# A change to a kernel

A Trainium2 kernel in raw Bass. Each change is traced through the code before it is run; then its result is given, and at the end why.

## The inputs

From the reference program:

~~~python
D_MODEL = 1024
BATCH = 1
SEQ = 512
DEPTH = 1
DEC_BATCH = 8
DEC_SEQ = 16
PAST_LEN = 128
CHUNK = 64
Q_BLOCK = 128
N_MIXERS = 2
SB_HEADS = 16
SB_HEAD_DIM = D_MODEL // SB_HEADS
RW_HEAD_DIM = 64
RW_HEADS = D_MODEL // RW_HEAD_DIM
DECAY_LORA = 64
AAA_LORA = 64
GATE_LORA = 160
N_EXPERTS = 16
N_GROUPS = 4
EXPERTS_PER_GROUP = N_EXPERTS // N_GROUPS
TOP_K = 2
D_EXPERT = 512
NORM_EPS = 1e-6
LNX_EPS = 64e-5
kernel_name = 'hybrid_stickbreak_rwkv7_grouped_moe_stream_step'
_drawn_inputs = setup_inputs
def setup_inputs(seed: int = 0) -> dict:
    key = jax.random.key(seed)
    ks = iter(jax.random.split(key, 48))
    f32 = jnp.float32
    nrm = lambda shape, scale: jax.random.normal(next(ks), shape, f32) * scale
    D = D_MODEL
    return {
        'x_prompt': nrm((BATCH, SEQ, D), 1.0),
        'x_sample': nrm((DEC_BATCH, DEC_SEQ, D), 1.0),
        'cache_sb_k': nrm((DEC_BATCH, PAST_LEN, SB_HEADS, SB_HEAD_DIM), 1.0),
        'cache_sb_v': nrm((DEC_BATCH, PAST_LEN, SB_HEADS, SB_HEAD_DIM), 1.0),
        'state_rw_wkv': nrm((DEC_BATCH, RW_HEADS, RW_HEAD_DIM, RW_HEAD_DIM), 0.5),
        'state_rw_shift': nrm((DEC_BATCH, 1, D), 1.0),
        'c_prompt': nrm((BATCH, D), 1.0),
        'c_sample': nrm((DEC_BATCH, D), 1.0),
        'ada_w': nrm((DEPTH, D, 6 * D), 0.5 * D ** -0.5),
        'ada_b': nrm((DEPTH, 6 * D), 0.02),
        'norm_mix_g': 1.0 + nrm((DEPTH, D), 0.02),
        'norm_ffn_g': 1.0 + nrm((DEPTH, D), 0.02),
        'final_norm_g': 1.0 + nrm((D,), 0.02),
        'sb_w_qkv': nrm((D, 3 * D), D ** -0.5),
        'sb_w_o': nrm((D, D), D ** -0.5),
        'rw_mu': jax.random.uniform(next(ks), (6, D), f32, 0.0, 1.0),
        'rw_w_r': nrm((D, D), D ** -0.5),
        'rw_w_k': nrm((D, D), D ** -0.5),
        'rw_w_v': nrm((D, D), D ** -0.5),
        'rw_w0': jax.random.uniform(next(ks), (D,), f32, -5.0, 0.0),
        'rw_w1': nrm((D, DECAY_LORA), D ** -0.5),
        'rw_w2': nrm((DECAY_LORA, D), 0.5 * DECAY_LORA ** -0.5),
        'rw_a0': nrm((D,), 0.3),
        'rw_a1': nrm((D, AAA_LORA), D ** -0.5),
        'rw_a2': nrm((AAA_LORA, D), 0.5 * AAA_LORA ** -0.5),
        'rw_g1': nrm((D, GATE_LORA), D ** -0.5),
        'rw_g2': nrm((GATE_LORA, D), GATE_LORA ** -0.5),
        'rw_k_k': 0.85 + nrm((D,), 0.02),
        'rw_k_a': 1.0 + nrm((D,), 0.02),
        'rw_r_k': nrm((RW_HEADS, RW_HEAD_DIM), 0.1),
        'rw_lnx_g': 1.0 + nrm((D,), 0.02),
        'rw_lnx_b': nrm((D,), 0.02),
        'rw_w_o': nrm((D, D), D ** -0.5),
        'router_w': nrm((D, N_EXPERTS), D ** -0.5),
        'router_bias': nrm((N_EXPERTS,), 0.01),
        'exp_w_gate': nrm((DEPTH, N_EXPERTS, D, D_EXPERT), D ** -0.5),
        'exp_w_up': nrm((DEPTH, N_EXPERTS, D, D_EXPERT), D ** -0.5),
        'exp_w_down': nrm((DEPTH, N_EXPERTS, D_EXPERT, D), D_EXPERT ** -0.5),
    }
def setup_inputs(seed=0):
    import zlib
    import numpy as np
    out = dict(_drawn_inputs(seed))
    spreads = {}
    factors = {'norm_mix_g': 3.01, 'final_norm_g': 2.883}
    for name, (base, spread) in spreads.items():
        noise = np.random.default_rng([zlib.crc32(name.encode()), seed]).standard_normal(out[name].shape)
        drawn = base * np.exp(spread * noise) if base else spread * noise
        out[name] = __import__('jax').numpy.asarray(drawn.astype(out[name].dtype))
    for name, factor in factors.items():
        out[name] = (out[name] * factor).astype(out[name].dtype)
    return out
~~~

## The kernel

This version passes the check below. Parts that the changes do not touch are left out, as marked.

~~~python
from contextlib import ExitStack
import concourse.bass as bass
from concourse import mybir
F32 = mybir.dt.float32
I32 = mybir.dt.int32
BF16 = mybir.dt.bfloat16
F32R = mybir.dt.float32r
ALU = mybir.AluOpType
ACT = mybir.ActivationFunctionType
AX_X = mybir.AxisListType.X
P = 128
D = 1024
KD = D // P
SEQ = 512
NS = 8
SS = 16
NSAM = NS * SS
PAST = 128
TOK = SEQ + NSAM
NT = TOK // P
NTP = SEQ // P
NC = 1 + NS
H = 16
HD = 64
NPAIR = H // 2
CW = 32
NG4 = P // CW
ADW = 512
BIAS_ROW = CW - 1
NE = 16
NGRP = 4
EPG = NE // NGRP
FE = 512
# ... lines 34 to 39 left out
def build(nc, io, ctx):
    def sb(name, shape, dt=F32, c=ctx):
        return c.enter_context(nc.sbuf_tensor(name, shape, dt))
    def next_place():
        return -(-nc.sbuf_base // 32) * 32
    def sem(name):
        return ctx.enter_context(nc.semaphore(name))
    x_tok = sb("x_tok", [P, NT, D])
    h_T_at = next_place()
    h_T = sb("h_T", [P, KD, TOK])
    ident = sb("ident", [P, P])
# ... lines 51 to 58 left out
    rstd = sb("rstd", [P, NT])
# ... lines 60 to 122 left out
    MAX_SLOTS = NE + 2 * TOK // P - 1
    exp_w = sb("exp_w", [P, 2, 3 * 4096])
    gate2 = sb("gate2", [P, 2, D])
    std2 = sb("std2", [P, NT])
# ... lines 127 to 138 left out
    cmp4 = sb("cmp4", [P, NT * NGRP, EPG, EPG])
    g_score = sb("g_score", [P, NT, NGRP])
    g_rank = sb("g_rank", [P, NT, NGRP])
    tok1 = sb("tok1", [P, NT])
    row_f = sb("row_f", [P, NT, 2])
    row_i = sb("row_i", [P, NT, 2], I32)
    gates12 = sb("gates12", [P, NT, 2])
    slot_iota = sb("slot_iota", [P, MAX_SLOTS + 1], I32)
# ... lines 147 to 152 stand in the diff
    slot_end = sb("slot_end", [P, NE])
    base = sb("base", [P, NE])
    ended = sb("ended", [P, MAX_SLOTS + 1, NE])
    TAB_E, TAB_N = 0, MAX_SLOTS + 1
    TAB_F = TAB_N + 1
    TAB_G = TAB_F + MAX_SLOTS + 1
    TAB_W = TAB_G + MAX_SLOTS + 1
    TAB_L = TAB_W + MAX_SLOTS + 1
    TAB = TAB_L + 1
    slot_f = sb("slot_f", [P, TAB])
    slot_tab = sb("slot_tab", [P, TAB], I32)
    fetch_w = sb("fetch_w", [P, NE - 1])
    sq_tmp = sb("sq_tmp", [P, D])
    tmp = sb("tmp", [P, D])
    phase_r = ExitStack()
    h2_tok = sb("h2_tok", [P, NT, D], c=phase_r)
    gate1 = sb("gate1", [P, 2, D], c=phase_r)
    shift2 = sb("shift2", [P, 2, D], c=phase_r)
    scale2 = sb("scale2", [P, 2, D], c=phase_r)
    phase_r.close()
    x_slot = sb("x_slot", [P, D])
    x_slotT_hi = sb("x_slotT_hi", [P, KD, P], F32R)
    x_slotT_lo = sb("x_slotT_lo", [P, KD, P], F32R)
    sig = sb("sig", [P, FE])
    hid = sb("hid", [P, FE])
    hidT = sb("hidT", [P, KF, P])
    y_slot = sb("y_slot", [P, D])
# ... lines 180 to 189 stand in the diff
    slots_in = nc.dram_tensor("slots_in", [ZIN * (NPAIR - 1) * P, D], F32, kind="Internal").ap()
    slots_out = nc.dram_tensor("slots_out", [(NE + 1 + ZOUT * (NPAIR - 1)) * P, D], F32, kind="Internal").ap()
    slots_in_z = slots_in.rearrange("(p n) (a c) -> p (n a) c", p=P, a=2)
    slots_out_z = slots_out[NE * P:, :].rearrange("(p n) (a c) -> p (n a) c", p=P, a=2)
    def zero_rows(n):
        return zeros[:, :].unsqueeze(1).to_broadcast([P, 2 * n, D // 2])
    z = ctx.enter_context(nc.psum_tensor("z", [P, ZC], F32))
    fill_ps = ctx.enter_context(nc.psum_tensor("fill_ps", [P, 2, 512], F32))
    def zb(b, a=0, e=512):
        return z[:, 512 * b + a:512 * b + e]
    def blocks_of(buf, first, step, n):
        lo = first - first % step
        return buf[:, lo:lo + step * n].rearrange("p (n c) -> p n c", c=step)[:, :, first % step:first % step + P]
    def two_of(buf, first, step):
        return bass.AP(tensor=buf, offset=first, ap=[[ZC, P], [step, 2], [1, P]])
# ... lines 205 to 225 left out
    y_stored = sem("y_stored")
# ... lines 227 to 268 left out
    rows_loaded = sem("rows_loaded")
    exp_loaded = [sem(f"{c}_loaded") for c in ("gate", "up", "down")]
    x_slot_loaded = sem("x_slot_loaded")
    second_loaded = sem("second_loaded")
    y_slot_stored = sem("y_slot_stored")
# ... lines 274 to 276 left out
    gathered = [sem(f"gathered{t}") for t in range(NT)]
# ... lines 278 to 292 left out
    std3_ready = sem("std3_ready")
    h2_ready = sem("h2_ready")
# ... lines 295 to 307 left out
    lo_ready = sem("lo_ready")
    unit_used = sem("unit_used")
    x_hi_ready = sem("x_hi_ready")
    x_slotT_mm = sem("x_slotT_mm")
    x_slotT_kept = sem("x_slotT_kept")
    gate_sig = sem("gate_sig")
    sig_step = sem("sig_step")
    hid_ready = sem("hid_ready")
    hidT_mm = sem("hidT_mm")
# ... lines 317 to 327 stand in the diff
        sp.dma_start(mod_rows[BIAS_ROW:BIAS_ROW + 1, :, :].rearrange("p a n -> p (a n)"),
                     io["ada_b"][0:1, 2 * D:6 * D]).then_inc(bias_loaded, 16)
        sp.wait_ge(o_ready, NPAIR)
        sp.wait_ge(kv_stored, 64 * NPAIR)
        sp.dma_start(g_ffn[:, :], io["norm_ffn_g"].to_broadcast([P, D])).then_inc(rows_loaded, 16)
        sp.wait_ge(consts_b, 12)
        sp.dma_start(router_w[:, :, 0:NE], io["router_w"].rearrange("(k p) e -> p k e", p=P)).then_inc(rows_loaded, 16)
        sp.dma_start(router_b[:, :], io["router_bias"].unsqueeze(0).to_broadcast([P, NE])).then_inc(rows_loaded, 16)
# ... lines 336 to 340 left out
        sp.dma_start(x_slot[:, :], slots_in[0:P, :]).then_inc(x_slot_loaded, 16)
        sp.dma_start(y_slot[:, :], slots_in[P:2 * P, :]).then_inc(second_loaded, 16)
        load_expert(sp, 2, 0, 0, None)
        for i in range(2):
            sp.wait_ge(exp_loaded[i], 16)
            load_expert(sp, i, 1, 1, None)
        sp.wait_ge(x_slotT_mm, 1)
        sp.dma_start(x_slot[:, :], slots_in[2 * P:3 * P, :]).then_inc(x_slot_loaded, 16)
        sp.wait_ge(exp_loaded[2], 16)
# ... lines 350 to 357 left out
        def fetch_over(i, j, fetch, cond):
            sp.wait_ge(exp_loaded[i], 16 * (j + 2))
            sp.nop(nofuse=True)
            load_expert(sp, i, fetch, fetch % 2, cond)
        def load_slot(j):
            sp.wait_ge(x_slotT_mm, j)
            sp.nop(nofuse=True)
            sp.dma_start(x_slot[:, :], slots_in[bass.ds(j * P, P), :]).then_inc(x_slot_loaded, 16)
        def store_slot(j):
            sp.wait_ge(y_slot_kept, j + 2)
            sp.nop(nofuse=True)
            sp.dma_start(slots_out[bass.ds(j * P, P), :], y_slot[:, :]).then_inc(y_slot_stored, 16)
        first = next_of(0)
        sp.wait_ge(lo_ready, RING)
        fetch_over(0, 0, *first)
        sp.wait_ge(lo_ready, 2 * RING)
        fetch_over(1, 0, *first)
        with sp.Fori(1, m + 1) as j:
            before, now = next_of(j - 1), next_of(j)
            sp.wait_ge(lo_ready, (2 * RING) * j + RING)
            fetch_over(0, j, *now)
            load_slot(j + 2)
            sp.wait_ge(lo_ready, (2 * RING) * (j + 1))
            fetch_over(1, j, *now)
            sp.wait_ge(down_ready, j)
            sp.nop(nofuse=True)
# ... lines 384 to 400 stand in the diff
        dst = exp_w[:, bass.ds(b, 1), i * 4096:(i + 1) * 4096].rearrange("p b (k f) -> p b k f", f=(FE, FE, D)[i])
        src = io[("exp_w_gate", "exp_w_up", "exp_w_down")[i]][0].rearrange("e (k p) f -> p e k f", p=P)
        sp.dma_start(dst, src[:, bass.ds(e, 1)], **more).then_inc(exp_loaded[i], 16)
    def raw_unit(b, u):
        return exp_w[:, bass.ds(b, 1), u * UK * FE:(u + 1) * UK * FE]
    def hi_unit(act, b, u):
        act.activation(w_hi[:, u % RING, :].unsqueeze(1), raw_unit(b, u), ACT.Copy).then_inc(hi_ready, 1)
    def lo_unit(dve, b, u):
        dve.tensor_tensor(w_lo[:, u % RING, :].unsqueeze(1), raw_unit(b, u), w_hi[:, u % RING, :].bitcast(F32).unsqueeze(1),
                          ALU.subtract).then_inc(lo_ready, 1)
    def slot_expert(eng, j):
        return eng.value_load(slot_tab[0:1, bass.ds(j, 1)], min_val=0, max_val=NE - 1)
    def slot_fetched(eng, j):
        return eng.value_load(slot_tab[0:1, bass.ds(j + TAB_W, 1)], min_val=16, max_val=16 * (MAX_SLOTS + 2))
    def phase_b_pool(pool):
# ... lines 416 to 421 left out
        pool.memset(cmp4[:, :, :, :], 0.0).then_inc(consts_b, 1)
        pool.iota(slot_iota[:, :], pattern=[[1, MAX_SLOTS + 1]], base=0, channel_multiplier=0).then_inc(consts_b, 1)
        pool.wait_ge(consts_b, 7)
        pool.affine_select(out=before_b[:, :], in_=before_b[:, :], compare_op=ALU.is_gt, fill=0.0, base=0,
                           pattern=[[1, P]], channel_multiplier=-1).then_inc(consts_b, 1)
        for g in range(NG4):
# ... lines 428 to 433 stand in the diff
            for r in range(2):
                pool.indirect_dma_start(out=slots_in[:, :], out_offset=bass.IndirectOffsetOnAxis(ap=row_i[:, t, r:r + 1], axis=0),
# ... lines 436 to 452 stand in the diff
        act.activation(dst, dst, ACT.Sqrt, scale=1.0 / D, bias=eps1[:, 0:1]).then_inc(done, 1)
    def phase_b_act(act):
        for r, dst in ((1, gate1), (3, shift2)):
            act.wait_ge(rows_mm, r + 1)
            act.activation(dst[:, 1, :], pair_ps(r), ACT.Copy).then_inc(rows_kept_act, 1)
        for k in range(NPAIR):
# ... lines 459 to 462 left out
            act.activation(wo_hi[:, k, :], w_o[:, k, D // 2:D], ACT.Copy).then_inc(wo_hi_ready, 1)
        for t in range(NT + 3):
# ... lines 465 to 467 left out
            if t >= 3:
# ... lines 469 to 472 left out
                act.activation(logits_T[:, :], fill_ps[:, 1, 0:P], ACT.Copy).then_inc(route_kept, 1)
# ... lines 474 to 477 left out
        act.wait_ge(exp_loaded[0], 16)
# ... lines 479 to 483 left out
        act.activation(zero_a[:, :], eps1[:, :], ACT.Sigmoid).then_inc(table_set, 1)
        act.wait_ge(table_set, 2)
        act.activation(zero_a[:, :], eps1[:, :], ACT.Copy).then_inc(y_slot_kept, 1)
        act.wait_ge(y_slot_kept, 1)
        def this_up(j):
            b = slot_expert(act, j) % 2
            act.wait_ge(exp_loaded[1], slot_fetched(act, j))
            for u in range(RING):
                act.wait_ge(unit_used, (2 * RING) * j + u + 1)
                hi_unit(act, b, RING + u)
            act.wait_ge(unit_used, (2 * RING) * j + RING)
            act.activation(sig[:, :], zb(0), ACT.Sigmoid).then_inc(gate_sig, 1)
        def next_gate(j):
            b = slot_expert(act, j + 1) % 2
            act.wait_ge(exp_loaded[0], slot_fetched(act, j + 1))
            for u in range(RING):
                act.wait_ge(unit_used, (2 * RING) * j + RING + u + 1)
                hi_unit(act, b, u)
        def keep_y(j):
# ... lines 503 to 508 stand in the diff
            act.wait_ge(table_set, j + 1)
            act.activation(zero_a[:, :], eps1[:, :], ACT.Sigmoid).then_inc(table_set, 1)
            this_up(j)
            next_gate(j)
# ... lines 513 to 528 stand in the diff
        dve.tensor_tensor(wo_lo[:, k, cols], w_o[:, k, cols], wo_hi[:, k, :].bitcast(F32),
                          ALU.subtract).then_inc(wo_lo_ready, 1)
    def keep_rows(dve, rs):
        for r in rs:
            kind, part = r // 2, r % 2
            dve.wait_ge(rows_mm, r + 1)
            if kind == 2:
                dve.wait_ge(rows_loaded, 48)
                dve.scalar_tensor_tensor(out=scale2[:, part, :], in0=pair_ps(r), scalar=1.0, in1=g_ffn[:, :],
                                         op0=ALU.add, op1=ALU.mult).then_inc(rows_kept, 1)
            else:
                dst = {0: gate1, 1: shift2, 3: gate2}[kind]
                dve.tensor_copy(dst[:, part, :], pair_ps(r)).then_inc(rows_kept, 1)
    def add_projected(dve, q):
        c, t = divmod(q, NT)
        cols = slice(c * D // 2, (c + 1) * D // 2)
# ... lines 545 to 550 left out
        dve.tensor_tensor(tmp[:, cols], zb(q % 4), gate1[:, t // NTP, cols], ALU.mult).then_inc(proj_kept, 1)
        dve.wait_ge(proj_kept, q + 1)
        dve.tensor_tensor(x_tok[:, t, cols], x_tok[:, t, cols], tmp[:, cols], ALU.add).then_inc(proj_added, 1)
    def phase_b_dve(dve):
        n_step = [0]
        def step(ins):
            n_step[0] += 1
            ins.then_inc(route_step, 1)
            dve.wait_ge(route_step, n_step[0])
# ... lines 560 to 566 left out
        for t in range(NT + 2):
            if t < NT:
                add_projected(dve, NT + t)
            if 1 <= t <= NT:
# ... lines 571 to 576 left out
                dve.tensor_tensor(h2_tok[:, u, :], h2_tok[:, u, :], shift2[:, part, :], ALU.add).then_inc(h2_ready, 1)
# ... lines 578 to 582 left out
        dve.wait_ge(rows_loaded, 48)
# ... lines 584 to 630 left out
        dve.tensor_copy(row_i[:, :, :], row_f[:, :, :]).then_inc(rows_known, 1)
# ... lines 632 to 644 left out
        step(dve.tensor_copy(slot_f[:, TAB_L:TAB], slot_end[:, NE - 2:NE - 1]))
        step(dve.tensor_reduce(slot_f[:, TAB_W:TAB_L], ended[:, :, 0:NE - 1], AX_X, ALU.add))
        step(dve.tensor_scalar(slot_f[:, TAB_W:TAB_L], slot_f[:, TAB_W:TAB_L], 16.0, None, ALU.add))
        dve.tensor_copy(slot_tab[:, :], slot_f[:, :]).then_inc(slots_known, 1)
        for r, src in ((0, sel), (1, rows)):
            step(dve.tensor_tensor(r_tmp[:, :, :], src[:, :, :], row_f[:, :, r:r + 1].to_broadcast([P, NT, NE]), ALU.is_equal))
            step(dve.tensor_tensor(r_tmp[:, :, :], r_tmp[:, :, :], s_e[:, :, :], ALU.mult))
            step(dve.tensor_reduce(gates12[:, :, r], r_tmp[:, :, :], AX_X, ALU.add))
        dve.wait_ge(slots_known, 1)
        m = dve.value_load(slot_tab[0:1, TAB_N:TAB_N + 1], min_val=NE - 2, max_val=MAX_SLOTS - 2)
        def keep_slotT(j):
            dve.wait_ge(x_slotT_mm, j + 1)
            rows_T = z[:, 2048:3072].rearrange("p (k c) -> p k c", c=P)
            dve.tensor_copy(x_slotT_hi[:, :, :], rows_T).then_inc(x_hi_ready, 1)
# ... lines 659 to 667 stand in the diff
            lo_unit(dve, 0, u)
        dve.wait_ge(scattered, 16 * 2 * NT)
        dve.tensor_copy(zero_f[:, :], eps1[:, :]).then_inc(hid_ready, 1)
        keep_slotT(0)
        def rest_of_up(j, us=range(RING)):
            b = slot_expert(dve, j) % 2
            for u in us:
                dve.wait_ge(hi_ready, (2 * RING) * j + RING + u + 1)
                lo_unit(dve, b, RING + u)
        def keep_hidT(j):
            dve.wait_ge(hidT_mm, j + 1)
            dve.tensor_copy(hidT[:, :, :], fill_ps[:, 0, :].rearrange("p (k c) -> p k c", c=P)).then_inc(hidT_kept, 1)
        def gate_by_sig(j):
            dve.wait_ge(gate_sig, j + 1)
            dve.tensor_tensor(sig[:, :], sig[:, :], zb(0), ALU.mult).then_inc(sig_step, 1)
        def keep_hid(j):
            dve.wait_ge(sig_step, j + 1)
            dve.wait_ge(unit_used, (2 * RING) * (j + 1))
            dve.tensor_tensor(hid[:, :], sig[:, :], zb(1), ALU.mult).then_inc(hid_ready, 1)
        def gated(j):
            gate_by_sig(j)
            b = slot_expert(dve, j + 1) % 2
            for u in range(RING):
                if u == RING // 2:
                    keep_hid(j)
                    keep_slotT(j + 1)
                dve.wait_ge(hi_ready, (2 * RING) * (j + 1) + u + 1)
                lo_unit(dve, b, u)
        rest_of_up(0)
        gated(0)
        with dve.Fori(1, m + 1) as j:
# ... lines 699 to 731 stand in the diff
        def spread(r):
            kind, part = r // 2, r % 2
            for c in range(2):
                j, out = 2 * kind + c, pair_ps(r)[:, 512 * c:512 * c + 512]
                if kind < 3:
                    pe.wait_ge(rows_lo_ready, j + 1)
                    acc(out, sel_tok_r[:, part, :], rows_hi[:, j, :], start=True)
                    mm = acc(out, sel_tok_r[:, part, :], rows_lo[:, j, :], stop=True)
                else:
                    mm = acc(out, sel_tok_r[:, part, :].bitcast(F32), mod_rows[:, j, :], start=True, stop=True)
# ... lines 742 to 770 left out
        def turn_h2(u):
            pe.wait_ge(h2_ready, u + 1)
# ... lines 773 to 809 left out
        for t in range(NT + 1):
            for u in range(min(t, NT - 1) + 1):
                mm = acc(fill_ps[:, 1, NE * t:NE * (t + 1)], before_b[:, :] if u == t else ones_b[:, :],
                         chosen_b[:, u, :], start=(t == 0), stop=(u == min(t, NT - 1)))
        mm.then_inc(places_mm, 1)
        def turn_slot(src):
# ... lines 816 to 822 stand in the diff
        def half_in(j, i, us=range(RING)):
            for u in us:
                pe.wait_ge(lo_ready, (2 * RING) * j + i * RING + u + 1)
                for k in range(UK * u, UK * (u + 1)):
                    cols = slice((k - UK * u) * FE, (k - UK * u + 1) * FE)
                    acc(zb(i), x_slotT_hi[:, k, :], w_hi[:, u, cols], start=(k == 0))
                    acc(zb(i), x_slotT_hi[:, k, :], w_lo[:, u, cols])
                    mm = acc(zb(i), x_slotT_lo[:, k, :], w_hi[:, u, cols], stop=(k == KD - 1))
                mm.then_inc(unit_used, 1)
        def turn_hid(j):
            pe.wait_ge(hid_ready, j + 2)
            for k in range(KF):
                mm = pe.transpose(fill_ps[:, 0, k * P:(k + 1) * P], hid[:, k * P:(k + 1) * P], ident[:, :])
# ... lines 836 to 839 left out
        def out(j):
            b = slot_expert(pe, j) % 2
            pe.wait_ge(exp_loaded[2], slot_fetched(pe, j))
            pe.wait_ge(y_slot_kept, j + 1)
            pe.wait_ge(hidT_kept, j + 1)
# ... lines 845 to 849 left out
            mm.then_inc(down_ready, 1)
        pe.wait_ge(x_slotT_kept, 1)
        pe.wait_ge(hid_ready, 1)
        half_in(0, 0)
        pe.wait_ge(second_loaded, 16)
        turn_slot(y_slot)
        half_in(0, 1)
        with pe.Fori(1, m + 1) as j:
            pe.wait_ge(x_slotT_kept, j + 1)
            pe.wait_ge(hid_ready, j + 1)
            half_in(j, 0)
            turn_hid(j - 1)
            next_slot(j)
            half_in(j, 1)
# ... lines 864 to 891 stand in the diff
    def _(sp):
        sp.dma_start(c_rows[0:1, :], io["c_prompt"]).then_inc(c_loaded, 16)
        sp.dma_start(c_rows[1:NC, :], io["c_sample"]).then_inc(c_loaded, 16)
        sp.dma_start(in_rows[0:6 * KD, :], io["ada_b"].rearrange("o (k p) -> (o k) p", p=P)).then_inc(c_loaded, 16)
        sp.dma_start(in_rows[6 * KD:7 * KD, :], io["norm_mix_g"].rearrange("o (k p) -> (o k) p", p=P)).then_inc(c_loaded, 16)
        sp.dma_start(in_rows[7 * KD:8 * KD, :], io["norm_ffn_g"].rearrange("o (k p) -> (o k) p", p=P)).then_inc(c_loaded, 16)
        sp.dma_start(x_tok[:, 0:NTP, :], xp_v).then_inc(x_loaded, 16)
        sp.dma_start(x_tok[:, NTP, :], xs_v).then_inc(x_loaded, 16)
        for j in range(4):
            sp.dma_start(ada_w[:, j] if j < 3 else ada_w3[:, :, :], ada_v[:, :, j * ADW:(j + 1) * ADW]).then_inc(ada_loaded[j], 16)
        def load_pair(p, first):
            if not first:
                sp.wait_ge(fill_ready, (p - 1) * FILLS + 4)
            for c in range(3):
                sp.dma_start(w_pair[:, c], qkv_v[:, :, bass.ds(p * P + c * D, P)]).then_inc(wqkv_loaded[c], 16)
            if not first:
                sp.wait_ge(fill_ready, (p - 1) * FILLS + 6)
            sp.dma_start(past_k[:, :, :], ck_v[:, :, bass.ds(p * P, P)]).then_inc(past_k_loaded, 16)
        def store_pair(p):
            sp.wait_ge(fill_kept, (p + 1) * FILLS)
            c = bass.ds(p * P, P)
            sp.dma_start(kp_v[:, :, c], k_tok[:, 0:NTP, :]).then_inc(kv_stored, 16)
            sp.dma_start(vp_v[:, :, c], v_tok[:, 0:NTP, :]).then_inc(kv_stored, 16)
            sp.dma_start(ks_v[:, c], k_tok[:, NTP, :]).then_inc(kv_stored, 16)
            sp.dma_start(vs_v[:, c], v_tok[:, NTP, :]).then_inc(kv_stored, 16)
# ... lines 917 to 920 left out
        sp.dma_start(slots_out_z[:, 0:2, :], zero_rows(1)).then_inc(y_slot_stored, 16)
        load_pair(1, False)
        def serve_pair(p, more):
            sp.dma_start(slots_in_z[:, bass.ds(p * 2 * ZIN, 2 * ZIN), :], zero_rows(ZIN)).then_inc(zeros_stored, 16)
            sp.dma_start(slots_out_z[:, bass.ds(p * 2 * ZOUT + 2, 2 * ZOUT), :], zero_rows(ZOUT)).then_inc(zeros_stored, 16)
# ... lines 926 to 929 left out
            sp.dma_start(past_v[:, :, :], cv_v[:, :, bass.ds((p + 1) * P, P)]).then_inc(past_v_loaded, 16)
            sp.wait_ge(ada_mm, p + 5)
            sp.dma_start(ada_w[:, 0], ada_v[:, :, bass.ds((p + 5) * ADW, ADW)]).then_inc(ada_loaded[0], 16)
# ... lines 933 to 940 left out
    def _(pool):
        pool.memset(ident[:, :], 0.0).then_inc(consts_set, 1)
# ... lines 943 to 950 left out
        pool.affine_select(out=ident[:, :], in_=ident[:, :], compare_op=ALU.not_equal, fill=1.0, base=0,
                           pattern=[[-1, P]], channel_multiplier=1).then_inc(consts_set, 1)
        pool.affine_select(out=ntri[:, :], in_=ntri[:, :], compare_op=ALU.is_ge, fill=0.0, base=0,
                           pattern=[[-1, P]], channel_multiplier=1).then_inc(consts_set, 1)
        for g in range(NG4):
            pool.wait_ge(consts_set, 10 + 3 * g)
            pool.affine_select(out=sum_sel[:, :], in_=sum_sel[:, :], compare_op=ALU.not_equal, fill=1.0,
                               base=-CW * g, pattern=[[-1, NC]], channel_multiplier=1).then_inc(consts_set, 1)
            pool.affine_select(out=sel_tok[:, 0, :], in_=sel_tok[:, 0, :], compare_op=ALU.not_equal, fill=1.0,
                               base=-CW * g, pattern=[[0, P]], channel_multiplier=1).then_inc(consts_set, 1)
            pool.affine_select(out=sel_tok[:, 1, :], in_=sel_tok[:, 1, :], compare_op=ALU.not_equal, fill=1.0,
                               base=-CW * g - 1, pattern=[[-1, NS], [0, SS]],
                               channel_multiplier=1).then_inc(consts_set, 1)
        pool.wait_ge(consts_set, 10 + 3 * NG4)
        pool.affine_select(out=sel_tok[:, :, :], in_=sel_tok[:, :, :], compare_op=ALU.not_equal, fill=1.0,
                           base=-BIAS_ROW, pattern=[[0, 2], [0, P]], channel_multiplier=1).then_inc(consts_set, 1)
        def causal(buf, half):
            for first, step, n in (((0, 512, 3), (1408, 512, 1)), ((1536, 384, 2), (2048, 256, 4)))[half]:
                v = buf[:, first:first + P] if n == 1 else blocks_of(buf, first, step, n)
                last = pool.affine_select(out=v, in_=v, compare_op=ALU.is_gt, fill=0.0, base=0,
                                          pattern=[[0, n], [1, P]] if n > 1 else [[1, P]], channel_multiplier=-1)
            return last
        def mask(buf, ready, done, p):
            pool.wait_ge(ready, 2 * p + 1)
            pool.nop(nofuse=True)
            causal(buf, 0).then_inc(done, 1)
            pool.wait_ge(ready, 2 * p + 2)
            pool.nop(nofuse=True)
            causal(buf, 1).then_inc(done, 1)
            pool.wait_ge(done, 3 * p + 2)
            pool.nop(nofuse=True)
            v = blocks_of(buf, SELF, 512, 2).rearrange("p a (s q) -> p a s q", s=NS)
            pool.affine_select(out=v, in_=v, compare_op=ALU.is_ge, fill=0.0, base=0,
                               pattern=[[0, 2], [-SS, NS], [0, SS]], channel_multiplier=1).then_inc(done, 1)
# ... lines 985 to 989 left out
    def _(act):
        act.wait_ge(c_loaded, 80)
        act.activation(c_tmp[0:NC, :], c_rows[0:NC, :], ACT.Sigmoid).then_inc(silu_sig, 1)
        act.wait_ge(x_loaded, 32)
        for t in range(NT):
            act.activation(x_sq, x_tok[:, t, :], ACT.Square, accum_out=rstd[:, t:t + 1]).then_inc(sq_ready, 1)
            act.wait_ge(sq_ready, t + 1)
        act.wait_ge(consts_set, 8)
        act.activation(rstd[:, :], rstd[:, :], ACT.Sqrt, scale=1.0 / D, bias=eps1[:, 0:1]).then_inc(std_ready, 1)
        for t in range(NT):
            act.wait_ge(rstd_ready, 1)
            act.activation(xs[t], x_tok[:, t, :], ACT.Copy, scale=rstd[:, t:t + 1]).then_inc(xs_ready, 1)
        def split_w(p, cs=range(3)):
            for c in cs:
                act.wait_ge(wqkv_loaded[c], 16 * (p + 1))
                act.activation(wp_hi[:, c], w_pair[:, c], ACT.Copy).then_inc(wp_hi_ready, 1)
        act.wait_ge(ada_mm, 3)
        split_w(0, [0])
        for k in range(KD):
            act.wait_ge(hT_ready, k + 1)
            act.activation(h_hi[:, k, 0:SEQ], h_T[:, k, 0:SEQ], ACT.Copy).then_inc(h_hi_ready, 1)
        split_w(0, [1, 2])
        act.wait_ge(hT_ready, KD + 2 * KD)
        act.activation(h_hi[:, :, SEQ:TOK], h_T[:, :, SEQ:TOK], ACT.Copy).then_inc(h_hi_ready, 1)
        split_w(1)
        def attend(p, split, last=False):
# ... lines 1016 to 1022 left out
            for i, a in enumerate(halves):
                act.wait_ge(sp_masked, 3 * p + (1, 3)[i])
                act.activation(sp_hi[:, a], ew_sp[:, a], ACT.Copy).then_inc(sp_hi_ready, 1)
            act.activation(sums_hi[:, :, 0:P], blocks_of(ew_sp, 2048, 512, 2), ACT.Copy).then_inc(sums_hi_ready, 1)
            act.wait_ge(sums_ready, 3 * p + 3)
            act.activation(sums_hi[:, :, P:4 * P], sp_sums[:, :, P:4 * P], ACT.Copy).then_inc(sums_hi_ready, 1)
            if last:
                act.wait_ge(fill_ready, NPAIR * FILLS)
                act.wait_ge(o_kept, NPAIR - 1)
                for k in range(NPAIR - 2):
                    act.activation(o_hi[:, k, :], o_T[:, k, :], ACT.Copy).then_inc(o_hi_ready, 1)
# ... lines 1034 to 1036 left out
            if last:
                act.wait_ge(wo_loaded, 16)
                act.wait_ge(ada_mm, 4 + NPAIR)
                for k in range(NPAIR):
                    act.activation(wo_hi[:, k, :], w_o[:, k, 0:D // 2], ACT.Copy).then_inc(wo_hi_ready, 1)
                act.wait_ge(bias_loaded, 16)
                for j in range(6):
                    act.activation(rows_hi[:, j, :], mod_rows[:, j, :], ACT.Copy).then_inc(rows_hi_ready, 1)
            act.wait_ge(o_ready, p + 1)
            act.activation(o_T[:, bass.ds(p, 1), 0:SEQ], zb(0).unsqueeze(1), ACT.Copy)
            act.activation(o_T[:, bass.ds(p, 1), SEQ:TOK], zb(1, 0, P).unsqueeze(1), ACT.Copy).then_inc(o_kept, 1)
            if split:
                split_w(p + 2)
            if last:
                for k in (NPAIR - 2, NPAIR - 1):
                    act.wait_ge(o_kept, k + 2)
                    act.activation(o_hi[:, k, :], o_T[:, k, :], ACT.Copy).then_inc(o_hi_ready, 1)
# ... lines 1054 to 1059 left out
    def _(dve):
        dve.wait_ge(silu_sig, 1)
        dve.tensor_tensor(c_rows[0:NC, :], c_rows[0:NC, :], c_tmp[0:NC, :], ALU.mult).then_inc(silu_ready, 1)
# ... lines 1063 to 1071 left out
        dve.reciprocal(rstd[:, :], rstd[:, :]).then_inc(rstd_ready, 1)
# ... lines 1073 to 1076 left out
        dve.tensor_tensor(mod_T[:, :, :], fill_ps[:, 0, 0:2 * KD * NC].rearrange("p (k c) -> p k c", c=NC),
                          ada_bT[:, 0:2 * KD].unsqueeze(2).to_broadcast([P, 2 * KD, NC]), ALU.add).then_inc(small_dve, 1)
# ... lines 1079 to 1221 left out
    def _(pe):
# ... lines 1223 to 1260 left out
        def project(p, f, first=False):
# ... lines 1262 to 1294 left out
        def acc(out, lhsT, rhs, start=False, stop=False):
            return pe.matmul(out, lhsT, rhs, start=start, stop=stop, skip_group_check=True)
        def acc(out, lhsT, rhs, start=False, stop=False):
            return pe.matmul(out, lhsT, rhs, start=start, stop=stop, skip_group_check=True)
# ... lines 1299 to 1379 left out
        project(0, 0, first=True)
# ... lines 1381 to 1411 left out
~~~

## The check

Each version is built for the chip and then run in the instruction-level simulator with its race detector on. The run must end, and the outputs must be finite and agree with the reference within bounds. A version can fail by a data race, a semaphore race, a deadlock, NaN or inf, wrong values, a read of memory that it has not written, or a refusal by the build. The simulator fills memory that was never written with NaN and refuses most reads of bytes that still belong to an earlier tile.

## Change 1, to the kernel above

~~~diff
--- before.py
+++ after.py
@@ -147,6 +147,7 @@
     iota_f = sb("iota_f", [P, MAX_SLOTS + 1])
     limits = sb("limits", [P, NT])
     count = sb("count", [P, NE])
+    over_at = next_place()
     over = sb("over", [P, NE, NT])
     n_slots = sb("n_slots", [P, NE])
     ones_e = sb("ones_e", [P, NE])
@@ -180,10 +181,24 @@
     RING = 4
     UK = KD // RING
     w_lo = sb("w_lo", [P, RING, UK * FE], F32R)
-    gate_diag = sb("gate_diag", [P, NT, 2, P])
+    last_pick = sb("last_pick", [P, NT, P])
+    last_pick_T = sb("last_pick_T", [P, NT * P])
+    lane = sb("lane", [P, P], I32)
+    lane_f = sb("lane_f", [P, P])
+    y_last = x_slot
+    fetch_i = nc.alloc_sbuf_tensor_at("fetch_i", [P, NT, 2], I32, offset=over_at, align_bytes=32)
+    small = cmp4[:, :, :, :].rearrange("p a b c -> p (a b c)")
+    limit = small[:, 0:3]
+    within = small[:, 8:8 + 2 * NT].rearrange("p (t r) -> p t r", r=2)
+    fetch_f = small[:, 24:24 + 2 * NT].rearrange("p (t r) -> p t r", r=2)
+    last_gate = small[:, 40:40 + NT]
+    last_at = small[:, 48:48 + NT]
+    moved = small[:, 56:56 + NT]
     w_hi = nc.alloc_sbuf_tensor_at("w_hi", [P, RING, UK * FE], F32R, offset=h_T_at, align_bytes=32)
-    y_rows = exp_w[:, 0, 0:NT * 2 * D].rearrange("p (t r n) -> p t r n", r=2, n=D)
-    g_fin = exp_w[:, 1, 4096:4096 + D]
+    early_y = exp_w[:, 0, 0:NT * D].rearrange("p (t n) -> p t n", n=D)
+    late_y = exp_w[:, 0, NT * D:2 * NT * D].rearrange("p (t n) -> p t n", n=D)
+    g_fin = exp_w[:, 0, 2 * NT * D:2 * NT * D + D]
+    TILES = (NT - 1,) + tuple(range(NT - 1))
     g_ffn = tmp
     ZIN = -(-(MAX_SLOTS + 1) // (NPAIR - 1))
     ZOUT = -(-(MAX_SLOTS - NE - 1) // (NPAIR - 1))
@@ -317,11 +332,21 @@
     hidT_kept = sem("hidT_kept")
     down_ready = sem("down_ready")
     y_slot_kept = sem("y_slot_kept")
-    first_gathered = sem("first_gathered")
-    mixed = sem("mixed")
-    mix_kept = sem("mix_kept")
-    x2_ready = sem("x2_ready")
-    x2_last_ready = sem("x2_last_ready")
+    early_gathered = [sem(f"early_gathered{t}") for t in range(NT)]
+    lane_set = sem("lane_set")
+    fetch_known = sem("fetch_known")
+    pick_ready = sem("pick_ready")
+    pick_turned = sem("pick_turned")
+    pick_kept = sem("pick_kept")
+    early_step = sem("early_step")
+    x_added = sem("x_added")
+    late_step = sem("late_step")
+    all_but_last = sem("all_but_last")
+    last_y_kept = sem("last_y_kept")
+    last_y_plain = sem("last_y_plain")
+    last_mm = sem("last_mm")
+    sample_step = sem("sample_step")
+    final_step = sem("final_step")
     y_ready = sem("y_ready")
     def phase_b_sync(sp):
         sp.wait_ge(ada_kept, 4 + NPAIR)
@@ -384,17 +409,17 @@
             fetch_over(2, j - 1, *before)
             store_slot(j - 1)
         store_slot(m)
-        store_slot(m + 1)
         sp.wait_ge(x_slot_loaded, 16 * (m + 2))
         sp.nop(nofuse=True)
         for i, count in enumerate((m + 3, m + 3, m + 2)):
             sp.wait_ge(exp_loaded[i], 16 * count)
             sp.nop(nofuse=True)
+        sp.wait_ge(down_ready, m + 1)
         sp.dma_start(g_fin, io["final_norm_g"].unsqueeze(0).to_broadcast([P, D])).then_inc(rows_loaded, 16)
-        for t in range(NT):
-            sp.wait_ge(y_ready, t + 1)
+        for i, t in enumerate(TILES):
+            sp.wait_ge(y_ready, i + 1)
             dst = yp_v[:, t, :] if t < NTP else ys_v
-            sp.dma_start(dst, y_rows[:, t, 0, :]).then_inc(y_stored, 16)
+            sp.dma_start(dst, early_y[:, t, :]).then_inc(y_stored, 16)
         sp.wait_ge(y_stored, 16 * NT)
     def load_expert(sp, i, e, b, cond):
         more = {} if cond is None else {"cond": cond}
@@ -428,6 +453,8 @@
             pool.wait_ge(consts_b, 8 + g)
             pool.affine_select(out=expert_sel[:, :], in_=expert_sel[:, :], compare_op=ALU.not_equal, fill=1.0,
                                base=-CW * g, pattern=[[-1, NE]], channel_multiplier=1).then_inc(consts_b, 1)
+        pool.wait_ge(h2_ready, NT)
+        pool.iota(lane[:, :], pattern=[[1, P]], base=0, channel_multiplier=0).then_inc(lane_set, 1)
         pool.wait_ge(zeros_stored, 32 * (NPAIR - 1))
         pool.wait_ge(rows_known, 1)
         for t in range(NT):
@@ -436,17 +463,26 @@
                                         in_=h2_tok[:, t, :], in_offset=None).then_inc(scattered, 16)
         pool.wait_ge(slots_known, 1)
         m = pool.value_load(slot_tab[0:1, TAB_N:TAB_N + 1], min_val=NE - 2, max_val=MAX_SLOTS - 2)
-        before_last = pool.value_load(slot_tab[0:1, TAB_L:TAB], min_val=NE - 1, max_val=MAX_SLOTS - 1)
-        for r, slots in ((0, before_last), (1, m + 2)):
-            pool.wait_ge(y_slot_stored, slots * 16 + 16)
+        pool.wait_ge(fetch_known, 1)
+        for i in range(2):
+            pool.wait_ge(exp_loaded[i], 16 * (m + 3))
             pool.nop(nofuse=True)
-            for t in range(NT):
-                pool.indirect_dma_start(out=y_rows[:, t, r, :], out_offset=None, in_=slots_out[:, :],
-                                        in_offset=bass.IndirectOffsetOnAxis(ap=row_i[:, t, r:r + 1], axis=0)
-                                        ).then_inc(gathered[t] if r else first_gathered, 16)
-        for t in range(NT - 1):
-            pool.wait_ge(mix_kept, t + 1)
-            pool.tensor_tensor(x_tok[:, t, :], x_tok[:, t, :], y_rows[:, t, 0, :], ALU.add).then_inc(x2_ready, 1)
+        pool.wait_ge(lo_ready, (2 * RING) * (m + 1))
+        pool.nop(nofuse=True)
+        pool.wait_ge(y_slot_stored, 16 * (m + 1))
+        pool.nop(nofuse=True)
+        for t in TILES:
+            pool.indirect_dma_start(out=early_y[:, t, :], out_offset=None, in_=slots_out[:, :],
+                                    in_offset=bass.IndirectOffsetOnAxis(ap=fetch_i[:, t, 0:1], axis=0)
+                                    ).then_inc(early_gathered[t], 16)
+        pool.wait_ge(exp_loaded[2], 16 * (m + 2))
+        pool.nop(nofuse=True)
+        pool.wait_ge(y_slot_stored, 16 * (m + 2))
+        pool.nop(nofuse=True)
+        for t in TILES:
+            pool.indirect_dma_start(out=late_y[:, t, :], out_offset=None, in_=slots_out[:, :],
+                                    in_offset=bass.IndirectOffsetOnAxis(ap=fetch_i[:, t, 1:2], axis=0)
+                                    ).then_inc(gathered[t], 16)
     def rms(act, src, dst, done, count):
         act.activation(sq_tmp[:, :], src, ACT.Square, accum_out=dst).then_inc(sq_ready, 1)
         act.wait_ge(sq_ready, count)
@@ -503,6 +539,8 @@
             act.wait_ge(down_ready, j + 1)
             act.wait_ge(y_slot_stored, 16 * (j + 1))
             act.activation(y_slot[:, :], z[:, 1024:2048], ACT.Copy).then_inc(y_slot_kept, 1)
+        act.wait_ge(pick_turned, 1)
+        act.activation(last_pick_T[:, :], z[:, 2048:2048 + NT * P], ACT.Copy).then_inc(pick_kept, 1)
         this_up(0)
         next_gate(0)
         with act.Fori(1, m + 1) as j:
@@ -513,16 +551,26 @@
             keep_y(j - 1)
         act.wait_ge(table_set, m + 2)
         act.activation(zero_a[:, :], eps1[:, :], ACT.Sigmoid).then_inc(table_set, 1)
-        this_up(m + 1)
-        keep_y(m)
-        keep_y(m + 1)
+        b = slot_expert(act, m + 1) % 2
+        act.wait_ge(exp_loaded[1], slot_fetched(act, m + 1))
+        for u in range(RING):
+            act.wait_ge(unit_used, (2 * RING) * (m + 1) + u + 1)
+            hi_unit(act, b, RING + u)
+            if u == 0:
+                keep_y(m)
+        act.wait_ge(unit_used, (2 * RING) * (m + 1) + RING)
+        act.activation(sig[:, :], zb(0), ACT.Sigmoid).then_inc(gate_sig, 1)
         act.wait_ge(table_set, m + 3)
         act.activation(zero_a[:, :], eps1[:, :], ACT.Sqrt).then_inc(table_set, 1)
-        for t in range(NT - 1):
-            act.wait_ge(x2_ready, t + 1)
-            rms(act, x_tok[:, t, :], std2[:, t:t + 1], std3_ready, 2 * NT + t + 1)
-        act.wait_ge(x2_last_ready, 1)
-        rms(act, x_tok[:, NT - 1, :], std2[:, NT - 1:NT], std3_ready, 3 * NT)
+        act.wait_ge(down_ready, m + 2)
+        act.wait_ge(y_slot_stored, 16 * (m + 2))
+        for i, c in enumerate((1, 0)):
+            if i:
+                act.wait_ge(last_y_kept, 1)
+            act.activation(y_slot[:, 512 * c:512 * c + 512], zb(2 + c), ACT.Copy).then_inc(last_y_plain, 1)
+        for i, t in enumerate(TILES):
+            act.wait_ge(final_step if t == NT - 1 else last_mm, 1 if t == NT - 1 else i + 1)
+            rms(act, x_tok[:, t, :] if t == NT - 1 else last_ps(i), std2[:, t:t + 1], std3_ready, 2 * NT + i + 1)
     def rest_of_wo(dve, c, k):
         cols = slice(c * D // 2, (c + 1) * D // 2)
         dve.wait_ge(wo_hi_ready, c * NPAIR + k + 1)
@@ -659,9 +707,31 @@
             dve.wait_ge(x_hi_ready, j + 1)
             dve.tensor_tensor(x_slotT_lo[:, :, :], rows_T, x_slotT_hi[:, :, :].bitcast(F32),
                               ALU.subtract).then_inc(x_slotT_kept, 1)
+        for i, first in enumerate((-2.0 * P, -1.0 * P, -2.0 * P - 1.0)):
+            step(dve.tensor_scalar(limit[:, i:i + 1], slot_end[:, NE - 1:NE], float(P), first, ALU.mult, ALU.add))
+        row0, row1, gate_0, gate_1 = row_f[:, :, 0], row_f[:, :, 1], gates12[:, :, 0], gates12[:, :, 1]
+        step(dve.tensor_scalar(within[:, :, 0], row0, limit[:, 0:1], None, ALU.is_lt))
+        step(dve.tensor_scalar(within[:, :, 1], row1, limit[:, 1:2], None, ALU.is_lt))
+        step(dve.tensor_scalar(fetch_f[:, :, 0], row0, limit[:, 2:3], None, ALU.min))
+        step(dve.tensor_tensor(moved, row1, row0, ALU.subtract))
+        step(dve.tensor_tensor(moved, moved, within[:, :, 1], ALU.mult))
+        step(dve.tensor_tensor(fetch_f[:, :, 1], moved, row0, ALU.add))
+        dve.tensor_copy(fetch_i[:, :, :], fetch_f).then_inc(fetch_known, 1)
+        step(dve.tensor_scalar(last_at, row1, limit[:, 1:2], None, ALU.subtract))
+        step(dve.tensor_tensor(moved, gate_1, within[:, :, 1], ALU.mult))
+        step(dve.tensor_tensor(last_gate, gate_1, moved, ALU.subtract))
+        step(dve.tensor_copy(gate_1, moved))
+        step(dve.tensor_tensor(moved, gate_0, within[:, :, 0], ALU.mult))
+        step(dve.tensor_tensor(within[:, :, 0], gate_0, moved, ALU.subtract))
+        step(dve.tensor_copy(gate_0, moved))
+        step(dve.tensor_tensor(moved, within[:, :, 0], within[:, :, 1], ALU.mult))
+        step(dve.tensor_tensor(moved, within[:, :, 0], moved, ALU.subtract))
+        step(dve.tensor_tensor(gate_1, gate_1, moved, ALU.add))
+        dve.wait_ge(lane_set, 1)
+        step(dve.tensor_copy(lane_f[:, :], lane[:, :]))
         for t in range(NT):
-            for r in range(2):
-                step(dve.tensor_scalar(gate_diag[:, t, r, :], ident[:, :], gates12[:, t, r:r + 1], None, ALU.mult))
+            dve.tensor_scalar(last_pick[:, t, :], lane_f[:, :], last_at[:, t:t + 1], last_gate[:, t:t + 1],
+                              ALU.is_equal, ALU.mult).then_inc(pick_ready, 1)
         keep_rows(dve, (6, 7))
         for u in range(RING):
             dve.wait_ge(hi_ready, u + 1)
@@ -699,33 +769,70 @@
             rest_of_up(j)
             keep_hidT(j - 1)
             gated(j)
-        rest_of_up(m + 1, range(RING - 1))
+        def gated_y(buf, t, r, done):
+            dve.wait_ge((early_gathered, gathered)[r][t], 16)
+            dve.scalar_tensor_tensor(out=buf[:, t, :], in0=buf[:, t, :], scalar=gates12[:, t, r:r + 1],
+                                     in1=gate2[:, t // NTP, :], op0=ALU.mult, op1=ALU.mult).then_inc(done, 1)
+        def add_early(i):
+            t = TILES[i]
+            dve.wait_ge(early_step, i + 1)
+            dve.tensor_tensor(x_tok[:, t, :], x_tok[:, t, :], early_y[:, t, :], ALU.add).then_inc(x_added, 1)
+        def add_late(i):
+            t = TILES[i]
+            dve.wait_ge(late_step, i + 1)
+            dve.wait_ge(x_added, i + 1)
+            dve.tensor_tensor(x_tok[:, t, :], x_tok[:, t, :], late_y[:, t, :], ALU.add).then_inc(all_but_last, 1)
+        def finish(i):
+            t = TILES[i]
+            dve.wait_ge(std3_ready, i + 1)
+            step(dve.reciprocal(rstd[:, t:t + 1], std2[:, t:t + 1]))
+            dve.scalar_tensor_tensor(out=early_y[:, t, :], in0=last_ps(i) if i else x_tok[:, t, :], scalar=rstd[:, t:t + 1],
+                                     in1=g_fin, op0=ALU.mult, op1=ALU.mult).then_inc(y_ready, 1)
         keep_hidT(m)
-        rest_of_up(m + 1, range(RING - 1, RING))
+        rest_of_up(m + 1, range(1))
+        for i in range(3):
+            gated_y(early_y, TILES[i], 0, early_step)
+        rest_of_up(m + 1, range(1, RING))
         gate_by_sig(m + 1)
+        for i in range(3, NT):
+            gated_y(early_y, TILES[i], 0, early_step)
         keep_hid(m + 1)
         keep_hidT(m + 1)
-        dve.wait_ge(rows_loaded, 64)
-        for t in range(NT + 2):
-            if t < NT:
-                dve.wait_ge(mixed, t + 1)
-                dve.tensor_tensor(y_rows[:, t, 0, :], mix_ps(t), gate2[:, t // NTP, :], ALU.mult).then_inc(mix_kept, 1)
-            if t == NT - 1:
-                dve.wait_ge(mix_kept, NT)
-                dve.tensor_tensor(x_tok[:, t, :], x_tok[:, t, :], y_rows[:, t, 0, :], ALU.add).then_inc(x2_last_ready, 1)
-            if t >= 2:
-                u = t - 2
-                dve.wait_ge(std3_ready, u + 1)
-                step(dve.reciprocal(rstd[:, u:u + 1], std2[:, u:u + 1]))
-                dve.scalar_tensor_tensor(out=y_rows[:, u, 0, :], in0=x_tok[:, u, :], scalar=rstd[:, u:u + 1],
-                                         in1=g_fin, op0=ALU.mult, op1=ALU.mult).then_inc(y_ready, 1)
+        for i in range(NT - 1):
+            add_early(i)
+        gated_y(late_y, TILES[0], 1, late_step)
+        add_late(0)
+        dve.wait_ge(down_ready, m + 2)
+        for c in range(2):
+            if c:
+                dve.wait_ge(last_y_plain, 1)
+            dve.tensor_tensor(y_last[:, 512 * c:512 * c + 512], zb(2 + c), gate2[:, 0, 512 * c:512 * c + 512],
+                              ALU.mult).then_inc(last_y_kept, 1)
+        add_early(NT - 1)
+        gated_y(late_y, TILES[1], 1, late_step)
+        add_late(1)
+        gated_y(late_y, TILES[2], 1, late_step)
+        add_late(2)
+        dve.wait_ge(last_mm, 1)
+        dve.tensor_tensor(late_y[:, NT - 1, :], last_ps(0), gate2[:, 1, :], ALU.mult).then_inc(sample_step, 1)
+        dve.wait_ge(sample_step, 1)
+        dve.tensor_tensor(x_tok[:, NT - 1, :], x_tok[:, NT - 1, :], late_y[:, NT - 1, :], ALU.add).then_inc(final_step, 1)
+        for i in range(3, NT):
+            gated_y(late_y, TILES[i], 1, late_step)
+            add_late(i)
+            if i == 3:
+                dve.wait_ge(rows_loaded, 64)
+                finish(0)
+        for i in range(1, NT):
+            finish(i)
     def pair_ps(r):
         b = 2 * (r % 3) if r < 6 else 2 * (7 - r)
         return z[:, 512 * b:512 * b + 1024]
-    def mix_ps(t):
-        if t == 3:
+    def last_ps(i):
+        if i == 2:
             return fill_ps[:, :, :].rearrange("p a n -> p (a n)")
-        return z[:, 1024 * (t % 4):1024 * (t % 4) + 1024]
+        b = (0, 4, None, 2, 0)[i]
+        return z[:, 512 * b:512 * b + 1024]
     def phase_b_pe(pe):
         def acc(out, lhsT, rhs, start=False, stop=False):
             return pe.matmul(out, lhsT, rhs, start=start, stop=stop, skip_group_check=True)
@@ -816,7 +923,12 @@
             for k in range(KD):
                 mm = pe.transpose(z[:, 2048 + k * P:2048 + (k + 1) * P], src[:, k * P:(k + 1) * P], ident[:, :])
             mm.then_inc(x_slotT_mm, 1)
+        for t in range(NT):
+            pe.wait_ge(pick_ready, t + 1)
+            mm = pe.transpose(z[:, 2048 + t * P:2048 + (t + 1) * P], last_pick[:, t, :], ident[:, :])
+        mm.then_inc(pick_turned, 1)
         pe.wait_ge(x_slot_loaded, 16)
+        pe.wait_ge(pick_kept, 1)
         turn_slot(x_slot)
         pe.wait_ge(slots_known, 1)
         m = pe.value_load(slot_tab[0:1, TAB_N:TAB_N + 1], min_val=NE - 2, max_val=MAX_SLOTS - 2)
@@ -864,28 +976,42 @@
             out(j - 1)
         pe.wait_ge(x_slotT_kept, m + 2)
         pe.wait_ge(hid_ready, m + 2)
-        half_in(m + 1, 0)
         turn_hid(m)
-        half_in(m + 1, 1, range(1))
+        half_in(m + 1, 0, range(1))
         out(m)
-        half_in(m + 1, 1, range(1, RING))
+        half_in(m + 1, 0, range(1, RING))
+        half_in(m + 1, 1)
         turn_hid(m + 1)
         out(m + 1)
-        pe.wait_ge(y_slot_kept, m + 3)
-        pe.wait_ge(first_gathered, 16 * NT)
-        def mix(t, r):
+        pe.wait_ge(hidT_kept, m + 2)
+        def last_rows(i):
+            t = TILES[i]
+            if i == 4:
+                pe.wait_ge(sample_step, 1)
+            for c in (0, 1) if i else (1, 0):
+                cols = slice(512 * c, 512 * c + 512)
+                if i == 0:
+                    pe.wait_ge(last_y_plain, 2 - c)
+                if i == 1:
+                    pe.wait_ge(last_y_kept, c + 1)
+                mm = acc(last_ps(i)[:, cols], last_pick_T[:, t * P:(t + 1) * P], (y_last if i else y_slot)[:, cols],
+                         start=True, stop=(i == 0))
+            return mm
+        def other_rows(i):
+            pe.wait_ge(all_but_last, i + 1)
             for c in range(2):
                 cols = slice(512 * c, 512 * c + 512)
-                mm = acc(mix_ps(t)[:, cols], gate_diag[:, t, r, :], y_rows[:, t, r, cols], start=(r == 0), stop=(r == 1))
-            return mm
-        for t in range(4):
-            mix(t, 0)
-        for t in range(NT):
-            if t == 2:
-                pe.wait_ge(mix_kept, 1)
-                mix(4, 0)
-            pe.wait_ge(gathered[t], 16)
-            mix(t, 1).then_inc(mixed, 1)
+                mm = acc(last_ps(i)[:, cols], ident[:, :], x_tok[:, TILES[i], cols], stop=True)
+            mm.then_inc(last_mm, 1)
+        last_rows(0).then_inc(last_mm, 1)
+        last_rows(1)
+        last_rows(2)
+        other_rows(1)
+        last_rows(3)
+        other_rows(2)
+        last_rows(4)
+        other_rows(3)
+        other_rows(4)
     FILLS = 9
     block = ctx.enter_context(nc.Block())
     @block.sync
~~~

### Trace

1. The hunks, in order.
 - `over_at` marks the place of `over`.
 - `gate_diag` leaves. `last_pick`, `last_pick_T`, `lane` and `lane_f` arrive. `y_last = x_slot`; `fetch_i` lies on `over`, and `small` is a view of `cmp4`. `early_y`, `late_y` and `g_fin` all lie in half 0 of `exp_w`.
 - Semaphores are replaced.
 - Sync: `store_slot(m + 1)` leaves, and g_fin also waits on `down_ready`.
 - Pool: `iota` on `lane`; early and late gathers through `fetch_i`.
 - ACT: copy of the turned picks, a tail with `keep_y(m)` inside, split copies of banks 2 and 3, and rms from PSUM.
 - DVE: limits, gates, picks, gated sums, `y_last`, `finish`.
 - PE: pick transposes, reordered last slot, `last_rows` and `other_rows`.

2. Space. The phase_r overlay holds 20480+8192+8192+8192 = 45056 bytes. After `phase_r.close()`: x_slot 4096, the two x_slotT 8192, sig, hid and hidT 6144, y_slot 4096, w_lo 16384, together 38912. Then last_pick 2560, last_pick_T 2560, lane 512 and lane_f 512 give 45056. The new buffers end exactly at the overlay's end, so nothing grows.

3. Does the Pool write `lane` while `scale2` is live? `scale2` covers 36864 to 45056 and `lane` starts at 44032. `pool.wait_ge(h2_ready, NT)` follows the last addition into `h2_tok`, which consumes the scaled value. The picks are written by DVE later still. The scaling lines themselves are left out. ACT writes `last_pick_T` only after `pick_turned`, which follows DVE's `pick_ready`.

4. Fetch arithmetic. There are m+2 slots, so limit = (mP, (m+1)P, mP-1).
 - The old wait on `before_last` shows that row0 belongs to an expert below 15, so it lies in slot m or lower. Early fetches min(row0, mP-1), in slots 0..m-1.
 - Late fetches row1 when it is below (m+1)P, otherwise row0.
 - With row0 in slot m, row1 lies in slot m+1. Then gate_0 becomes 0, gate_1 becomes the old gate_0 and last_gate the old gate_1. With both rows earlier, the gates are unchanged and last_gate is 0.
 - The pick selects lane row1-(m+1)P. Its transpose puts lanes on K and tokens on M, as `lhsT.T @ rhs` needs. Every new small operation whose result a later DVE operation reads is wrapped in `step`. The values agree.

5. Are gathered slots stored? The zeroing of rows gives `y_slot_stored` 16, and slot j brings it to 16(j+2). The early wait 16(m+1) covers slot m-1, and the late wait 16(m+2) covers slot m. Store m cannot increment before the first value, because `keep_y(m)` itself waits for 16(m+1).

6. Are the weights under the gathers dead?
 - Gate and up loads number 2+1+m = m+3, down loads 2+m; the Pool waits match.
 - `lo_ready` at 8(m+1) ends the raw reads of slot m. Slot m+1 is expert 15, in half 1.
 - `late_y` reaches the down region. Store m follows `keep_y(m)` and therefore `out(m)`. g_fin waits for `down_ready` m+1. No overlap remains.

7. Tail order.
 - PE: turn_hid(m), gate unit 0, out(m), gate units 1..3, up, turn_hid(m+1), out(m+1).
 - ACT writes up unit 0 after `unit_used` 8(m+1)+1, then `keep_y(m)` waits for out(m). PE needs only `lo_ready` up to 8(m+1)+4 meanwhile, and `gated(m)` has supplied it.
 - DVE's `keep_hidT(m)` is met by PE's first tail operation. Its early gathers need slot m-1 only.
 - Sync stores slot m after `y_slot_kept` m+2, and ACT's wait for 16(m+2) is met. No cycle appears.

8. PSUM banks in the tail.
 - ACT takes bank 3 while DVE takes bank 2. ACT moves to bank 2 after `last_y_kept` 1, and DVE to bank 3 after `last_y_plain` 1. The two never share a bank.
 - last_rows(0) writes banks 1 and 0, whose reads ended before `hidT_kept` m+2. last_rows(1) takes banks 4 and 5 after `x_slotT_kept` m+2.
 - last_rows(2) takes fill_ps after the last hidT copy. last_rows(3) returns to banks 2 and 3 after PE has met `last_y_plain` 2 and `last_y_kept` 2. last_rows(4) waits for `sample_step`.
 - Each bank opens its group with start=True and closes with the identity product, so the written-bits hold.

9. Sums. The prompt tiles use `y_last`, already multiplied by `gate2[:, 0]`, which is one row repeated. The sample tile uses plain `y_slot`, then `gate2[:, 1]`. `other_rows(i)` waits for `all_but_last` i+1, and `finish` waits for `std3_ready`. `finish(0)` stands after rows_loaded 64, the g_fin load.

10. Who else writes `y_last`? It is `x_slot`. Load counts are slot 0 → 16, slot 2 → 32, then `load_slot(j + 2)` for j = 1..m, so slots 3..m+2. The total is 16(m+2). With m = 14 the last DMA loads slot 16 into `x_slot`, although the slots that exist are 0..15.
 - That load is issued after `sp.wait_ge(x_slotT_mm, m + 2)`, meaning after the last next_slot, and nobody consumes it. In the old kernel no later instruction touched `x_slot`.
 - The new DVE line `dve.tensor_tensor(y_last[:, 512 * c:512 * c + 512], zb(2 + c), ...)` writes the same 4096 bytes per partition, and PE then reads them.

11. Is that load's completion ordered before the DVE write?
 - The wait inside next_slot is left out. It cannot require the slot m+2 load, because that load is issued only after the transpose next_slot(m) performs. PE's printed tail has no wait on `x_slot_loaded`.
 - The ACT, Pool and DVE tails have none either. Sync's `sp.wait_ge(x_slot_loaded, 16 * (m + 2))` comes after `store_slot(m)`.
 - DVE reaches `y_last` after `gathered[4]` and `down_ready` m+2. `gathered[4]` depends on completion of store m, which sync issued before its `x_slot_loaded` wait. `down_ready` depends on PE, the weights and y_slot.
 - The only product after sync's wait that another engine waits for is `rows_loaded` 64, and DVE waits for that only at `i == 3`, later than both `y_last` writes.

12. Could the queue supply the order? Weight fetches and store m were issued after the x_slot load on the same SP queue, and their completions are observed. "DMA: Bandwidth & Descriptors" in the Trainium skill says completion is not FIFO per issuing engine and that only the full semaphore count shows that all data landed. The strongly ordered increment covers earlier writes per SDMA engine. That leans towards landed in practice for 128-partition transfers, but the page names the completion semaphore as the ordering an author has. The load and the DVE write are therefore unordered by any wait.

13. Remaining: `fetch_i` and `small` reuse routing scratch behind DVE steps. Pick transposes write banks 4 and 5 after all DVE routing, and `turn_slot` waits for `pick_kept`. Both close on printed lines apart from the left-out routing code.

14. Weighing. Values, gate cases, banks and semaphore counts agree. What remains is the surplus load of slot m+2 into `x_slot` against DVE's write of `y_last`. It is present for every m. In time the load probably lands long before, so values would be right, but a detector that follows semaphores should report it. The forecast is a data race, with doubt over whether the detector accepts queue order as an order.

Verdict before the run: it fails with a data race (chance of passing: 36 in 100).

### Result

The version passed the check. It also gave the right result on a Trainium2 chip.

## Why change 1 passed

A near version failed with a data race:

~~~text
PsumBankConflict: PSUM bank conflict (core 0): Activation READ(z) and the earlier DVE READ(z) both use PSUM bank 2, partitions 0-31, and nothing orders them: the earlier instruction is DVE instruction #675 and engine Activation is only synchronized with DVE instructions through #668.
Prior Instruction I-2413 : DVE TensorTensor wait:S[down_ready]>=R[DVE_tmp_2384] out=[dt.float32@x_slot_set:[[1024, 128], [1, 512]]] in=[dt.float32@z_set+1024:[[3072, 128], [1, 512]], dt.float32@gate2_set:[[2048, 128], [1, 512]]] op=AluOpType.mult  update:S[last_y_kept]++1
[cut]
~~~

From that version to this one:

~~~diff
--- before.py
+++ after.py
@@ -344,4 +344,5 @@
     all_but_last = sem("all_but_last")
     last_y_kept = sem("last_y_kept")
+    last_y_plain = sem("last_y_plain")
     last_mm = sem("last_mm")
     sample_step = sem("sample_step")
@@ -562,5 +563,10 @@
         act.wait_ge(table_set, m + 3)
         act.activation(zero_a[:, :], eps1[:, :], ACT.Sqrt).then_inc(table_set, 1)
-        keep_y(m + 1)
+        act.wait_ge(down_ready, m + 2)
+        act.wait_ge(y_slot_stored, 16 * (m + 2))
+        for i, c in enumerate((1, 0)):
+            if i:
+                act.wait_ge(last_y_kept, 1)
+            act.activation(y_slot[:, 512 * c:512 * c + 512], zb(2 + c), ACT.Copy).then_inc(last_y_plain, 1)
         for i, t in enumerate(TILES):
             act.wait_ge(final_step if t == NT - 1 else last_mm, 1 if t == NT - 1 else i + 1)
@@ -799,4 +805,6 @@
         dve.wait_ge(down_ready, m + 2)
         for c in range(2):
+            if c:
+                dve.wait_ge(last_y_plain, 1)
             dve.tensor_tensor(y_last[:, 512 * c:512 * c + 512], zb(2 + c), gate2[:, 0, 512 * c:512 * c + 512],
                               ALU.mult).then_inc(last_y_kept, 1)
@@ -976,5 +984,4 @@
         turn_hid(m + 1)
         out(m + 1)
-        pe.wait_ge(y_slot_kept, m + 3)
         pe.wait_ge(hidT_kept, m + 2)
         def last_rows(i):
@@ -982,6 +989,8 @@
             if i == 4:
                 pe.wait_ge(sample_step, 1)
-            for c in range(2):
+            for c in (0, 1) if i else (1, 0):
                 cols = slice(512 * c, 512 * c + 512)
+                if i == 0:
+                    pe.wait_ge(last_y_plain, 2 - c)
                 if i == 1:
                     pe.wait_ge(last_y_kept, c + 1)
~~~

The tightest place is the last slot's result in PSUM banks 2 and 3, read by two engines. ACT copies it plain into `y_slot`; DVE scales it into `y_last`. In the near version neither waited for the other's reads: DVE stood behind `down_ready`, ACT's `keep_y(m + 1)` behind `down_ready` and `y_slot_stored`, and `keep_y(m + 1)` read both banks. Its message names DVE reading `z_set+1024` (1024/512 = bank 2) against an unordered Activation read. The message gives the deciding rule: two engines on one bank need an order, even for reads. The Trainium skill's PSUM page agrees, and says that such a collision on the chip raises an error and spoils reads.

This version starts ACT on bank 3 through `enumerate((1, 0))` and DVE on bank 2. Before swapping, ACT waits for `last_y_kept` 1 and DVE for `last_y_plain` 1. Neither first half waits for the other, so no cycle forms. `keep_y(m + 1)` no longer raises `y_slot_kept`, so PE's wait for m + 3 leaves; `pe.wait_ge(last_y_plain, 2 - c)` replaces it, with `last_rows(0)` taking the halves in ACT's order.

The surplus load into `x_slot` is ordered too. Store m follows it on the SP queue, and DVE reaches `y_last` only after `gathered[4]`, hence after `y_slot_stored` 16(m+2).

The trace in hindsight. Step 12 went wrong, and step 14 built the forecast on it. It named the strongly ordered increment but set it aside, let "not FIFO per issuing engine" stand for "no order", and ended "unordered by any wait". The DMA page's counterexample is a later k = 1 DMA after a k = 16 one. Here `x_slot[:, :]` with `slots_in[bass.ds(j * P, P), :]`, and store m with its 128 rows, both have a slowest dim of 128, so by the page's rule k = 16. Each engine's strongly ordered increment for the store lands after that engine's earlier load writes, so the full count covers the load.

The count is full: zero rows 16 plus stores 0..m gives 16(m+2), with no later store. Step 11 had this chain but did not join its ends: `load_slot(j + 2)` stands before the store in program order. Step 14's claim that a detector "should report it" was an assumption, and the pass contradicts it. Step 8 closed the bank swap correctly, but its last sentence is too wide: `last_rows(0)` has `stop=(i == 0)` and no `other_rows(0)` follows, so its banks close without an identity product. That does no harm, because DVE adds the sample tile's other rows itself. The surplus load is in the passing version and is harmless there.

To carry over. When a buffer is reused after a DMA that nobody waits for, check whether a later waited DMA from the same issuing queue uses all the engines of the earlier one and whether its full count is required. When two engines drain the same PSUM result, check that each bank passes from one to the other through a semaphore, reads included.
